# A change to a kernel

A Trainium2 kernel in Tile. Each change is traced through the code before it is run; then its result is given, and at the end why.

## The inputs

From the reference program:

~~~python
D_MODEL = 1024
BATCH = 1
SEQ = 256
DEPTH = 1
HEAD_DIM = 64
NSA_HEADS = D_MODEL // (2 * HEAD_DIM)
NSA_KV_GROUPS = max(1, NSA_HEADS // 4)
NSA_HPG = NSA_HEADS // NSA_KV_GROUPS
NSA_CMP_LEN = 32
NSA_CMP_STRIDE = 16
NSA_CMP_HID = 128
NSA_SEL_BLOCK = 64
NSA_SEL_TOP = 16
NSA_WINDOW = 512
NSA_Q_CHUNK = 64
MOBA_HEADS = D_MODEL // (2 * HEAD_DIM)
MOBA_BLOCK = 256
MOBA_TOP = 3
MOBA_Q_CHUNK = 32
N_EXPERTS = 32
TOP_K = 4
D_FF = 1024
SWIGLU_LIMIT = 7.0
SWIGLU_ALPHA = 1.702
MOE_BLOCK = 128
EPS = 1e-6
NEG = -1e30
FORCE_SCORE = 1e4
NSA_W = NSA_HEADS * HEAD_DIM
NSA_KV_W = NSA_KV_GROUPS * HEAD_DIM
MOBA_W = MOBA_HEADS * HEAD_DIM
MIX_W = NSA_W + MOBA_W
IN_WIDTHS = (NSA_W, NSA_KV_W, NSA_KV_W, NSA_KV_W, NSA_KV_W, NSA_KV_W, NSA_KV_W,
             3 * NSA_HEADS, MOBA_W, MOBA_W, MOBA_W)
IN_W = sum(IN_WIDTHS)
_gather_blocks = jax.vmap(jax.vmap(lambda blocks, idx: blocks[idx]))
DEPTH_2 = 2
N_META = 16
N_MIXERS = 2
SB_HEADS = 16
Q_BLOCK = 128
LRU_BLOCKS = 8
def setup_inputs(seed=0):
    out = dict(first_inputs(seed))
    for name, value in second_inputs(seed + 1).items():
        if name != "x":
            out[name + "_2"] = value
    return out
def setup_inputs(seed=0):
    import zlib
    import numpy as np
    out = dict(_drawn_inputs(seed))
    spreads = {}
    factors = {'ada_b': 2.932,
     'ln1_g': 8.0,
     'ln2_g': 4.435,
     'nsa_q_gain': 8.0,
     'nsa_k_gain': 8.0,
     'nsa_cmp_pos': 3.545,
     'moba_q_gain': 8.0,
     'moba_k_gain': 8.0,
     'router_b': 3.46,
     'exp_b1': 8.0,
     'exp_b2': 42.502,
     'norm_mix_2': 3.074,
     'lru_conv_b_2': 49.584,
     'lru_b_rg_2': 200.0,
     'lru_b_ig_2': 163.539,
     'norm_final_2': 23.533,
     'norm_mlp_2': 6.531}
    for name, (base, spread) in spreads.items():
        noise = np.random.default_rng([zlib.crc32(name.encode()), seed]).standard_normal(out[name].shape)
        drawn = base * np.exp(spread * noise) if base else spread * noise
        out[name] = jnp.asarray(drawn.astype(out[name].dtype))
    for name, factor in factors.items():
        out[name] = (out[name] * factor).astype(out[name].dtype)
    return out
~~~

## The kernel

This version passes the check below. Parts that the changes do not touch are left out, as marked.

~~~python
from contextlib import ExitStack
import numpy as np
import concourse.bass as bass
from concourse import mybir
F32 = mybir.dt.float32
F32R = mybir.dt.float32r
BF16 = mybir.dt.bfloat16
I32 = mybir.dt.int32
U32 = mybir.dt.uint32
AF = mybir.ActivationFunctionType
ALU = mybir.AluOpType
AX = mybir.AxisListType
ET = mybir.EngineType
PSUM = bass.MemoryType.PSUM
NEG = -1.0e30
EPS = 1e-6
S = 256
META = 16
NT = META + S
N_EXP = 32
N_WIDE = 2
N_FIRST = 2
LNEXP = "natural_log_exp_and_others"
def _consts():
    k = np.arange(128)
    a = np.arange(32)
    keep, once = {}, {}
    keep["ident"] = np.eye(128)
    keep["mean"] = np.full((128, 128), 1.0 / 1024)
    sel = np.zeros((128, 48))
# ... lines 31 to 69 left out
    once["keyrow"] = np.tile(ko, (128, 1))
# ... lines 71 to 73 left out
    once["caprow"] = np.tile(np.where(a < N_EXP - N_WIDE, 64.0, 128.0), (128, 1))
# ... lines 75 to 101 left out
    return off, np.ascontiguousarray(np.concatenate(cols, axis=1)), np.ascontiguousarray(x0)
class Stream:
    def __init__(self, nc, raw, spl, depth, ahead, cut):
        self.nc, self.raw, self.spl = nc, raw, spl
        self.items, self.units, self.raws = [], [], []
        self.left, self.tiles, self.done = [], {}, {}
        self.base = self.n_load = self.n_split = self.n_get = self.n_raw = 0
        self.ahead, self.cut = ahead, cut
        self.limit = self.hold = None
        self.bufs = [(lambda: raw.tile([128, 2048], F32, name="wraw", tag="wraw"), None, -1)] * depth
    def widen(self, places, until):
        self.bufs = [(p, until, -1) for p in places] + self.bufs
# ... lines 114 to 138 left out
    def split_to(self, n):
        nc = self.nc
        while self.n_split < min(n, len(self.units) if self.hold is None else self.hold):
            u = self.n_split
            i, view = self.units[u]
            if i >= self.n_load:
                break
            src = view(self.tiles[i])
            w = self.spl.tile([128, 2, 1024], F32R, name="wsp", tag="wsp")
            hi, lo = w[:, 0], w[:, 1]
            sh = src.shape
            hv, lv, lr = hi, lo, hi.bitcast(F32)
            if len(sh) == 3:
                hv, lv, lr = (x.rearrange("p (a b) -> p a b", a=sh[1]) for x in (hv, lv, lr))
            elif len(sh) == 4:
                hv, lv, lr = (x.rearrange("p (a b c) -> p a b c", a=sh[1], b=sh[2]) for x in (hv, lv, lr))
            nc.scalar.copy(out=hv, in_=src)
            e = nc.gpsimd if self.cut[u % len(self.cut)] == "P" else nc.vector
            e.tensor_tensor(out=lv, in0=src, in1=lr, op=ALU.subtract)
            self.done[u] = (hi, lo)
            self.n_split += 1
            self.left[i] -= 1
            if self.left[i] == 0:
                del self.tiles[i]
                self.pump()
# ... lines 164 to 168 left out
    def get_raw(self):
        i = self.raws[self.n_raw]
        self.n_raw += 1
        def used():
            self.left[i] = 0
            del self.tiles[i]
            self.pump()
        return self.tiles[i], used
# ... lines 177 to 190 left out
class Ker:
    def __init__(self, ctx, tc, A, coff, tap=None):
        self.ctx, self.tc, self.nc, self.A = ctx, tc, tc.nc, A
# ... lines 194 to 196 left out
    def pool(self, name, bufs=1, space=None, ctx=None):
# ... lines 198 to 203 left out
    def at(self, n, f):
        while len(self.bg) <= n:
            self.bg.append(lambda: None)
# ... lines 207 to 211 left out
    def later(self, f, now=False):
        self.soon.append(f)
        if now:
            self.flush()
    def flush(self, keep=0):
        while len(self.soon) > keep:
            self.soon.pop(0)()
# ... lines 219 to 221 left out
    def mm3(self, o, wh, wl, xh, xl, first, last):
        mm = self.nc.tensor.matmul
        mm(o, lhsT=wh, rhs=xh, start=first, stop=False)
        mm(o, lhsT=wh, rhs=xl, start=False, stop=False)
        mm(o, lhsT=wl, rhs=xh, start=False, stop=last)
    def rsqrt(self, out, ms, tmp, tmp2, e=None):
        nc = self.nc
        p = out.shape[0]
        v = e or nc.vector
        nc.scalar.activation(out=out, in_=ms, func=AF.Ln, bias=self.eps[:p])
        nc.vector.tensor_scalar(out=tmp2, in0=ms, scalar1=EPS, scalar2=None, op0=ALU.add)
        nc.scalar.activation(out=out, in_=out, func=AF.Exp, scale=-0.5)
        v.tensor_tensor(out=tmp, in0=out, in1=out, op=ALU.mult)
        v.tensor_tensor(out=tmp, in0=tmp, in1=tmp2, op=ALU.mult)
        v.tensor_scalar(out=tmp, in0=tmp, scalar1=-0.5, scalar2=1.5, op0=ALU.mult, op1=ALU.add)
        v.tensor_tensor(out=out, in0=out, in1=tmp, op=ALU.mult)
    def square_in(self, k, src, n):
        nc = self.nc
        if k == 0:
            self.ss = self.ps_m.tile([128, 512], F32, name="ss", tag="ss", bufs=1)
        sq = self.tmp.tile([128, NT], F32, name="sq", tag="sq")
        nc.scalar.activation(out=sq[:, :n], in_=src, func=AF.Square)
        ss = self.ss
        self.later(lambda: nc.tensor.matmul(ss[:, :n], lhsT=self.c("mean"), rhs=sq[:, :n], start=(k == 0), stop=(k == 7)),
                   k == 7)
    def ar(self, tag, shape, dt, name):
        return self.arena.tile(shape, dt, name=name, tag="ar_" + tag)
    def widen(self, tags, until):
        self.st.widen([lambda t=t: self.ar(t, [128, 2048], F32, "wraw_" + t) for t in tags], until)
    def widen_split(self, until):
        st = self.st
        st.widen([lambda: st.spl.tile([128, 2048], F32, name="wraw_s", tag="wsp") for _ in range(5)], until)
    def setup(self):
        nc, A = self.nc, self.A
# ... lines 256 to 262 left out
        def c(name):
            o, n = self.koff[name]
            return self.cst[:, o:o + n]
# ... lines 266 to 268 left out
        self.mod = self.vec[:, o:o + 48]
# ... lines 270 to 275 left out
    def queue_pre(self):
        A, st = self.A, self.st
        ada = A["ada_w"][0]
        def add_ada(s, q):
            st.add([(_v("p (k n) -> p k n", k=2),
                     ada[q * 256:q * 256 + 256, s * 1024:s * 1024 + 1024].rearrange("(k p) n -> p k n", p=128))], ["raw"])
        rest = [(s, q) for s in (2, 4, 3, 5) for q in range(4)]
        def more(n=1):
# ... lines 284 to 293 stand in the diff
            st.add([(lambda t, g=g: t.rearrange("p (k g r) -> p k g r", k=8, g=2)[:, :, g], src[:, :, g, c * 128:c * 128 + 128])
                    for g in range(2)],
                   [lambda t, m=m: t.rearrange("p (k g r) -> p k g r", k=8, g=2)[:, :, :, m * 64:m * 64 + 64]
                    for m in range(2)])
            st.add([(lambda t, b=b: t.rearrange("p (l h) -> p l h", l=16)[64 * b:64 * b + 64],
# ... lines 299 to 317 left out
            st.add([(lambda t, b=b: t.rearrange("p (k n) -> p k n", k=4)[64 * b:64 * b + 64],
                     wo[256 * b:256 * b + 256, cs].rearrange("(k p) n -> p k n", p=64)) for b in range(2)],
                   [lambda t, m=m: t.rearrange("p (k n) -> p k n", k=4)[:, :, m * 256:m * 256 + 256] for m in range(2)])
            more()
# ... lines 322 to 365 stand in the diff
            if not self.side or (self.side[0][0] and st.raws[st.n_raw] not in st.tiles):
                break
            self.side.pop(0)[1]()
    def dense_t(self, m, xh, xl, n, evac, naux=1):
        wh, wl = (x.rearrange("p (k m) -> p k m", k=8) for x in self.st.get())
        ps = self.ps_d.tile([128, 512], F32, name="dps", tag="dps")
# ... lines 372 to 380 left out
    def dense_v(self, xh, xl, evac):
        mm = self.nc.tensor.matmul
        ps = [self.ps_d.tile([128, 512], F32, name="dps", tag="dps") for _ in range(2)]
# ... lines 384 to 397 left out
    def pre(self):
        nc, A, tc = self.nc, self.A, self.tc
        h = self.h
        X = slice(META, NT)
        ident = self.c("ident")
        with ExitStack() as ctx:
            pp = self.pp = self.pool("pre", ctx=ctx)
            self.ps_m = self.pool("ps_m", 1, PSUM, ctx=ctx)
            pa = self.pa = self.pool("ps_a", 1, PSUM, ctx=ctx)
            self.ps_d = self.pool("ps_d", 2, PSUM, ctx=ctx)
            oncet = self.ar("s5", [128, 2048], F32, "once")
            once = oncet[:, 0:A["once"].shape[1]]
            vvt = self.vvt = self.ar("b1", [128, 2048], F32, "vvt")
            self.k0, self.k1 = vvt[:, 1536:2048], oncet[:, 1536:2048]
# ... lines 412 to 418 left out
            def oc(name):
                o, n = self.ooff[name]
                return once[:, o:o + n]
            self.oc = oc
            cond = self.cond = pp.tile([128, 8], F32, name="cond")
# ... lines 424 to 426 left out
            nc.scalar.activation(out=cond, in_=cv, func=AF.Exp, scale=-1.0)
            nc.vector.tensor_scalar(out=cond, in0=cond, scalar1=1.0, scalar2=None, op0=ALU.add)
            nc.vector.reciprocal(out=cond, in_=cond)
            nc.vector.tensor_tensor(out=cond, in0=cond, in1=cv, op=ALU.mult)
            self.spread = self.ar("sg", [32, 16, 64], F32, "spread")
            nc.gpsimd.tensor_copy(out=self.spread, in_=ident[0:32, 0:16].unsqueeze(2).to_broadcast([32, 16, 64]))
            self.identb = self.cp.tile([128, 128], BF16, name="identb")
# ... lines 434 to 487 stand in the diff
            for k in range(8):
                sh = self.mod[:, k:k + 1]
                nc.scalar.activation(out=hh[:, k], in_=xT[:, k], func=AF.Identity, bias=sh)
# ... lines 491 to 499 stand in the diff
            self.route()
    def side_to(self, left):
        while len(self.side) > left:
            self.side.pop(0)[1]()
    def mixer(self, H, L):
# ... lines 505 to 508 left out
        nc, pp, oc, pa = self.nc, self.pp, self.oc, self.pa
        h = self.h
        X = slice(META, NT)
        ident = self.c("ident")
        nop = lambda: None
        zs = [self.ar("r0", [128, 8, S], F32, "z")]
        alibi = self.ar("s6", [128, 8, 384], BF16, "alibi")
        gh = pp.tile([128, 8, 24], F32R, name="gh")
        gl = pp.tile([128, 8, 24], F32R, name="gl")
        self.split(gh, gl, wg)
        w2dd = pp.tile([128, 2, 64], F32, name="w2dd")
        nc.gpsimd.tensor_copy(out=w2dd, in_=w2k[:, 0].unsqueeze(1).to_broadcast([128, 2, 64]))
        gain8 = pp.tile([128, 2], F32, name="gain8")
        for j, nm in enumerate(("nsa_q_gain", "moba_q_gain")):
# ... lines 523 to 533 left out
        def hid_part(i, q):
            def go():
                if q == 0:
                    state["hid"] = *self.st.get_raw(), self.ps_m.tile([128, 512], F32, name="hid", tag="m")
                w1, used, ps = state["hid"]
                w1 = w1.rearrange("p (l h) -> p l h", l=16)
                for l in range(4 * q, 4 * q + 4):
                    nc.tensor.matmul(ps[:, 0:31], lhsT=w1[:, l], rhs=kc[i][:, l], start=(l == 0), stop=(l == 15))
                if q == 3:
                    used()
                    hidden(i, ps)
            return go
        def hidden(i, ps):
            x = pp.tile([128, 2, 16], F32, name=f"hx{i}")
            t = pp.tile([128, 32], F32, name=f"ht{i}")
            e = pp.tile([128, 32], F32, name=f"he{i}")
# ... lines 550 to 563 left out
            hid.append(xf)
        kcbd = pp.tile([128, 32], F32, name="kcbd")
        kr = pp.tile([128, 4, 32], F32, name="kr")
        hd = pp.tile([128, 4, 32], F32, name="hd")
        def ckeys():
            ps = self.ps_m.tile([128, 512], F32, name="kcp", tag="m")
# ... lines 570 to 572 left out
            nc.gpsimd.tensor_copy(out=hd, in_=hid[1].unsqueeze(1).to_broadcast([128, 4, 32]))
            nc.gpsimd.memset(kcbd, 0.0)
        def cnorm():
            ps = self.ps_m.tile([128, 512], F32, name="kcs", tag="m")
# ... lines 577 to 590 left out
        def ev_norm(group, i, n):
            def evac(m, ps):
# ... lines 593 to 597 left out
                sel = oc("hsel")[:, 30 - 2 * i:62 - 2 * i]
# ... lines 599 to 607 left out
        def scaled(group, i, gain):
            def go():
                t = zs[group][:, i]
                ps = self.ps_m.tile([128, 512], F32, name="hb", tag="m")
                nc.tensor.matmul(ps[:, 0:S], lhsT=self.spread[:, 2 * i:2 * i + 2].rearrange("p a b -> p (a b)"),
                                 rhs=state[group, "r"][:, 0], start=True, stop=True)
                nc.vector.scalar_tensor_tensor(out=t, in0=t, scalar=gain, in1=ps[:, 0:S], op0=ALU.mult, op1=ALU.mult)
# ... lines 615 to 680 left out
        def attend(n, t, q, k, v, heads, g, first, last):
            p, pt = aps[:, n % 2], pts[:, n % 2]
            st = {}
            def scores():
# ... lines 685 to 701 left out
                rs = m[:, 2, 0:4].rearrange("p (c a) -> p c a", c=2)
                for a in range(2):
                    for c, (o, n) in enumerate(((0, 128), (128, 256))):
                        nc.scalar.activation(out=p[:, a, o:o + n], in_=sp[:, a, o:o + n], func=AF.Exp,
                                             bias=ng[:, c, a:a + 1], accum_out=rs[:, c, a:a + 1])
            def soft():
                m = st["m"]
                rs = m[:, 2, 0:4].rearrange("p (c a) -> p c a", c=2)
                nc.vector.reciprocal(out=m[:, 2, 0:4], in_=m[:, 2, 0:4])
                if g is not None:
                    nc.vector.tensor_tensor(out=rs, in0=rs, in1=g, op=ALU.mult)
                for a in range(2):
                    for c, (o, n) in enumerate(((0, 128), (128, 256))):
                        nc.vector.tensor_scalar(out=p[:, a, o:o + n], in0=p[:, a, o:o + n], scalar1=rs[:, c, a:a + 1],
                                                scalar2=None, op0=ALU.mult)
            def turn():
                for a in range(2):
                    tp = (self.ps_m if a else pa).tile([128, 512], F32, name="tp", tag="m" if a else "tp")
                    for b in range(3):
                        nc.tensor.transpose(tp[:, b * 128:b * 128 + 128], p[:, a, b * 128:b * 128 + 128], ident)
                    if a:
                        nc.vector.tensor_copy(out=pt[:, a], in_=tp[:, 0:384])
                    else:
                        nc.scalar.copy(out=pt[:, a], in_=tp[:, 0:384])
            def values():
                if first:
                    ots[t] = self.ps_m.tile([128, 512], F32, name="ot", tag="ot", bufs=1)
                ot = ots[t]
                if first == "c":
                    nc.tensor.matmul(ot[:, 0:S], lhsT=vcz[:, t].rearrange("p g d -> p (g d)"), rhs=ptc, start=True, stop=False)
                for b, (o, n, q0) in enumerate(((0, 256, 0), (256, 128, 128))):
                    for a in range(2):
                        nc.tensor.matmul(ot[64 * a:64 * a + 64, q0:S], lhsT=v(a, b), rhs=pt[:, a, o:o + n],
                                         start=(first is True and b == 0), stop=(last and b == 1))
                if last:
                    self.split(self.oh[:, t], self.ol[:, t], ot[:, 0:S])
# ... lines 738 to 740 left out
        for t in range(4):
            hd2 = (t, t + 4)
            ats.append(attend(2 * t, t, qn[:, t], ksel, lambda a, b: vsw[:, b, 64 * a:64 * a + 64], hd2, gate(1, t), "c", False))
            ats.append(attend(2 * t + 1, t, qn[:, t], kwin, lambda a, b: vsw[:, b, 128 + 64 * a:192 + 64 * a], hd2, gate(2, t),
                              None, True))
        for t in range(4):
            ats.append(attend(8 + t, 4 + t, qm[:, t], kmo[:, t],
# ... lines 748 to 750 left out
        for i in range(n + 2):
            if i == 8:
                n_nsa = len(steps)
            if i >= 2:
                steps.append(ats[i - 2][2])
            if i < n:
                steps.append(ats[i][0])
# ... lines 758 to 762 left out
            steps.append(end)
        self.bg = [cvals, cscores, nop, csoft, nop, cturn] + steps[:n_nsa]
        self.st.cut = "P"
# ... lines 766 to 772 left out
        while rest or norms:
            self.bg += rest[:1] + norms[:1]
            rest, norms = rest[1:], norms[1:]
        self.bg += steps[n_nsa + 1:]
        for i in range(2):
# ... lines 778 to 785 stand in the diff
                wh, wl = (x.rearrange("p (k m) -> p k m", k=4) for x in self.st.get())
                for j in range(2):
                    m = 2 * u + j
                    ms = slice(j * 128, j * 128 + 128)
                    ps = self.ps_d.tile([128, 512], F32, name="dps", tag="dps")
# ... lines 791 to 795 left out
                        if k % 2:
                            self.fill()
                    self.aux()
                    nc.vector.scalar_tensor_tensor(out=h[:, m, X], in0=ps[:, :S], scalar=g1[:, m:m + 1], in1=h[:, m, X],
                                                   op0=ALU.mult, op1=ALU.add)
# ... lines 801 to 807 stand in the diff
        self.b1 = self.ar("b1", [64, 2048], F32R, "b1")
        self.route_early()
        self.widen(("r0", "r1", "r2", "r3"), self.post_first)
        self.st.cut = "DP"
        w_out_half(4, self.route_tile)
    def route_early(self):
        nc, A, pp, oc = self.nc, self.A, self.pp, self.oc
        ident = self.c("ident")
        a2 = self.a2 = self.cp.tile([128, 8], F32, name="a2")
        nc.vector.scalar_tensor_tensor(out=a2, in0=self.mod[:, 32:40], scalar=1.0, in1=self.V8("ln2_g"),
# ... lines 818 to 820 left out
        self.rwa = pp.tile([128, 8, 32], F32, name="rwa")
        nc.vector.tensor_tensor(out=self.rwa, in0=rw, in1=a2.unsqueeze(2).to_broadcast([128, 8, 32]), op=ALU.mult)
    def tables(self):
        nc, pp, oc = self.nc, self.pp, self.oc
# ... lines 825 to 828 left out
        self.before, self.onesb = cast("before", BF16, pp), cast("ones", BF16, pp)
# ... lines 830 to 834 left out
    def route_bias(self):
        nc, pp, oc = self.nc, self.pp, self.oc
# ... lines 837 to 839 left out
        nc.vector.tensor_tensor(out=t, in0=rw, in1=self.mod[:, 24:32].unsqueeze(2).to_broadcast([128, 8, 32]), op=ALU.mult)
        u = self.xn[:, 0, 256:288]
        nc.vector.tensor_reduce(out=u, in_=t.rearrange("p k e -> p e k"), axis=AX.X, op=ALU.add)
        nc.vector.scalar_tensor_tensor(out=u[0:32], in0=self.c("ident")[0:32, 0:32], scalar=self.V("rb")[0:32], in1=u[0:32],
                                       op0=ALU.mult, op1=ALU.add)
        self.lgb = pp.tile([128, 32], F32, name="lgbs")
        def spread():
            ps = self.ps_m.tile([128, 512], F32, name="lgb", tag="m")
# ... lines 848 to 850 left out
    def route_tile(self, m):
        nc = self.nc
        x = self.h[:, m, META:NT]
        if m == 0:
            self.ms = self.pp.tile([128, 2, 4], F32, name="ms")
            self.xn = self.ar("s2", [128, 2, 1024], F32, "xn")
            self.lt = self.ps_m.tile([128, 512], F32, name="lt", tag="ss", bufs=1)
            nat = self.pa.tile([128, 2, 512], F32, name="nat", tag="sc")
            self.nat = [[nat[:, 0], nat[:, 1]],
                        [self.pa.tile([128, 512], F32, name="nat", tag="tp"),
                         self.ps_m.tile([128, 512], F32, name="nat", tag="ot", bufs=1)]]
        def products():
# ... lines 863 to 866 left out
            for c in range(2):
                nc.tensor.transpose(self.nat[c][m // 4][:, m % 4 * 128:m % 4 * 128 + 128], x[:, c * 128:c * 128 + 128],
                                    self.c("ident"))
            if m in (3, 6, 7):
                o, n = {3: (0, 512), 6: (0, 384), 7: (384, 128)}[m]
                for c in range(2):
                    nc.scalar.activation(out=self.xn[:, c, 512:512 + n], in_=self.nat[c][m // 4][:, o:o + n], func=AF.Square, scale=2.0 ** -5,
                                         accum_out=self.ms[:, c, m // 3:m // 3 + 1] if m < 7 else self.ms[:, c, 0:1])
        self.later(products, m == 7)
        if m == 4:
            nc.scalar.copy(out=self.b1, in_=self.b1a)
            nc.gpsimd.tensor_tensor(out=self.b1[32:64], in0=self.b1a[32:64], in1=self.b1[32:64].bitcast(F32), op=ALU.subtract)
            self.widen(("s6",), self.known - 8)
        self.aux()
# ... lines 881 to 887 stand in the diff
        h = self.h
        X = slice(META, NT)
        ident = self.c("ident")
        self.widen(("s0",), self.known)
# ... lines 892 to 896 left out
        ms = pp.tile([128, 2], F32, name="mst")
        nc.vector.tensor_reduce(out=ms, in_=self.ms[:, :, 0:3], axis=AX.X, op=ALU.add)
        self.rsqrt(rn[:, 0], ms, rn[:, 1], rn[:, 2])
        lg = pp.tile([128, 2, 32], F32, name="lg")
        for c in range(2):
# ... lines 902 to 907 stand in the diff
        def rows(q, c, e):
            o = slice(q * 512, q * 512 + 512)
            r, hi, lo, x = rn[:, 0, c:c + 1], self.h2h[:, c, o], self.h2l[:, c, o], self.nat[c][q]
            if e is nc.scalar:
                e.activation(out=hi, in_=x, func=AF.Copy, scale=r)
            elif e is nc.vector:
                e.scalar_tensor_tensor(out=lo, in0=x, scalar=r, in1=hi.bitcast(F32), op0=ALU.mult, op1=ALU.subtract)
            else:
                nc.scalar.activation(out=xn[:, c, o], in_=x, func=AF.Copy, scale=r)
# ... lines 917 to 920 left out
        mx = pp.tile([128, 2, 8], F32, name="mx")
        ix = pp.tile([128, 2, 8], U32, name="ix")
        ixf = pp.tile([128, 2, 4], F32, name="ixf")
# ... lines 924 to 926 left out
        sel = pp.tile([128, 2, 32], BF16, name="sel")
# ... lines 928 to 936 left out
        nc.vector.tensor_tensor(out=eq, in0=iota[:, 0:32].unsqueeze(1).to_broadcast([128, 8, 32]),
                                in1=ixf.rearrange("p c j -> p (c j)").unsqueeze(2).to_broadcast([128, 8, 32]), op=ALU.is_equal)
        with nc.allow_low_precision("zeros and ones"):
            nc.vector.tensor_reduce(out=sel, in_=eq.rearrange("p (c j) e -> p c e j", c=2), axis=AX.X, op=ALU.add)
# ... lines 941 to 943 left out
        rk = self.ps_m.tile([128, 512], F32, name="rk", tag="ss", bufs=1)
        mm(rk[0:32, 96:97], lhsT=sel[:, 0], rhs=self.onesb[:, 0:1], start=True, stop=False)
        mm(rk[0:32, 96:97], lhsT=sel[:, 1], rhs=self.onesb[:, 0:1], start=False, stop=True)
        mm(rk[:, 64:96], lhsT=self.onesb, rhs=sel[:, 0], start=True, stop=False)
        mm(rk[:, 64:96], lhsT=self.onesb, rhs=sel[:, 1], start=False, stop=True)
        mm(rk[:, 0:32], lhsT=self.before, rhs=sel[:, 0], start=True, stop=True)
        mm(rk[:, 32:64], lhsT=self.onesb, rhs=sel[:, 0], start=True, stop=False)
        mm(rk[:, 32:64], lhsT=self.before, rhs=sel[:, 1], start=False, stop=True)
        kr = pp.tile([32, 32], F32, name="keyr")
        kc = pp.tile([32, 4], F32, name="keyc")
# ... lines 954 to 957 left out
        slot = pp.tile([128, 2, 32], F32, name="slot")
        nc.vector.scalar_tensor_tensor(out=slot, in0=rk[:, 0:64].rearrange("p (c e) -> p c e", c=2), scalar=1.0, in1=sel,
# ... lines 960 to 962 left out
        nc.vector.tensor_reduce(out=kc[:, 1:2], in_=kr, axis=AX.X, op=ALU.add)
# ... lines 964 to 966 left out
        ids = self.ps_d.tile([128, 512], F32, name="ids", tag="dps")
# ... lines 968 to 970 left out
        tp = self.ps_m.tile([128, 512], F32, name="slt", tag="m")
        for c in range(2):
            nc.tensor.transpose(tp[0:32, c * 128:c * 128 + 128], slot[:, c], ident)
        sT = self.sT = self.k1[0:32]
        nc.vector.tensor_copy(out=sT[:, 0:256], in_=tp[0:32, 0:256])
        ps = self.ps_d.tile([128, 512], F32, name="slp", tag="dps")
# ... lines 977 to 979 left out
        nc.vector.tensor_copy(out=self.slotp, in_=ps[:, 0:64].rearrange("p (c e) -> p c e", c=2))
        self.P2 = mp.tile([64, 32], F32R, name="P2")
        self.e2 = mp.tile([64, 32], F32R, name="e2")
        for j in range(2):
# ... lines 984 to 990 stand in the diff
        r = pool.tile([128, 2], F32, name="gr")
        nc.vector.reciprocal(out=r, in_=self.sm[:, 2:4])
        g = pool.tile([128, 2, 4], F32, name="gn")
        nc.vector.tensor_tensor(out=g, in0=self.g4, in1=r.unsqueeze(2).to_broadcast([128, 2, 4]), op=ALU.mult)
        eg = pool.tile([128, 8, 32], F32, name="geq")
        nc.vector.tensor_tensor(out=eg, in0=self.eq, in1=g.rearrange("p c j -> p (c j)").unsqueeze(2).to_broadcast([128, 8, 32]),
                                op=ALU.mult)
        G = pool.tile([128, 2, 32], F32, name="G")
        nc.vector.tensor_reduce(out=G, in_=eg.rearrange("p (c j) e -> p c e j", c=2), axis=AX.X, op=ALU.add)
        self.tap("G", G)
        return G
    def gates_t(self, G, ps):
        for c in range(2):
            self.nc.tensor.transpose(ps[0:32, c * 128:c * 128 + 128], G[:, c], self.c("ident"))
        return ps[0:32, 0:256]
    def gate_steps(self):
# ... lines 1007 to 1009 left out
        sg0 = self.ar("sg", [32, 512], F32, "sg0")
        gates = []
        def by_token():
            gates.append(self.gates(self.ep))
# ... lines 1014 to 1023 left out
        def bias2(m):
            def go():
                pb = self.pm.tile([128, 512], F32, name="pb", tag="m")
                nc.tensor.matmul(pb[:, 0:S], lhsT=self.b2[:, m * 128:m * 128 + 128], rhs=self.GT, start=True, stop=True)
                nc.vector.scalar_tensor_tensor(out=self.h[:, m, META:NT], in0=pb[:, 0:S], scalar=self.mod[:, 40 + m:41 + m],
                                               in1=self.h[:, m, META:NT], op0=ALU.mult, op1=ALU.add)
            return go
        def beyond():
# ... lines 1032 to 1034 left out
            nc.vector.tensor_reduce(out=kc[:, 0:1], in_=kr, axis=AX.X, op=ALU.add)
            ov = self.ov = mp.tile([32, S], F32, name="ov")
            nc.vector.tensor_scalar(out=ov, in0=self.sT[:, 0:256], scalar1=kc[:, 0:1], scalar2=None, op0=ALU.is_ge)
            nc.vector.tensor_reduce(out=kc[:, 1:2], in_=ov, axis=AX.X, op=ALU.add)
# ... lines 1039 to 1046 left out
    def overflow(self):
        nc, A, tc = self.nc, self.A, self.tc
        h = self.h
        X = slice(META, NT)
        n = nc.values_load(self.nov[0:1, 0:1], min_val=0, max_val=1024, skip_runtime_bounds_check_because="a count of tokens")
        with tc.If(n > 0):
            ep, pm = self.ep, self.pm
            h2 = self.ar("s2", [128, 8, S], F32, "h2")
            xr = self.ar("s1", [128, 2, 1024], F32, "ovr")
            nc.vector.tensor_tensor(out=xr, in0=self.h2h.bitcast(F32), in1=self.h2l.bitcast(F32), op=ALU.add)
            for k in range(8):
                rb = pm.tile([128, 512], F32, name="ovt", tag="m")
                for c in range(2):
                    nc.tensor.transpose(rb[:, c * 128:c * 128 + 128], xr[:, c, k * 128:k * 128 + 128], self.c("ident"))
                nc.scalar.activation(out=h2[:, k], in_=rb[:, 0:S], func=AF.Identity, bias=self.mod[:, 24 + k:25 + k],
                                     scale=self.a2[:, k:k + 1])
# ... lines 1063 to 1106 left out
        A, st = self.A, self.st
        st.hold = len(st.units)
# ... lines 1109 to 1138 left out
    def moe(self):
        nc, tc = self.nc, self.tc
        with ExitStack() as ctx:
# ... lines 1142 to 1152 left out
            for i in range(n + 1):
                if i < n:
# ... lines 1155 to 1163 left out
                    first, second = self.act_steps(self.jobs[i], ctxs[i])
# ... lines 1165 to 1181 left out
    def gather(self, gi):
# ... lines 1183 to 1187 left out
        sel = self.ep.tile([128, 2, 256], F32R, name="S", tag="S")
# ... lines 1189 to 1196 left out
        def tile(k):
            def go():
                g = self.pm.tile([128, 512], F32, name="gp", tag="m")[:, 0:tot]
                ks = slice(k * 128, k * 128 + 128)
                for i, x in enumerate((self.h2h, self.h2l)):
                    for c in range(2):
                        nc.tensor.matmul(g, lhsT=x[:, c, ks], rhs=sel[:, c, 0:tot], start=(i == c == 0), stop=(i == c == 1))
                nc.vector.tensor_scalar(out=xs[:, k, 0:tot], in0=g, scalar1=self.a2[:, k:k + 1],
                                        scalar2=self.mod[:, 24 + k:25 + k], op0=ALU.mult, op1=ALU.add)
            return go
# ... lines 1207 to 1235 left out
    def act_steps(self, job, c):
# ... lines 1237 to 1245 left out
        def fold(*ns):
            def go():
                os = [(g, l)[n // 2][R, (n % 2) * 512:(n % 2) * 512 + 512] for n in ns]
                for n, o in zip(ns, os):
                    nc.scalar.copy(out=o, in_=u[n][64:128])
                for n, o in zip(ns, os):
                    nc.vector.tensor_tensor(out=o, in0=u[n][R], in1=o, op=ALU.add)
# ... lines 1253 to 1265 left out
            st = c["st"] = ep.tile([128, S], F32R, name="st", tag="st", bufs=2)
# ... lines 1267 to 1273 left out
        def turn(q):
            def go():
                if q == 0:
                    c["at"] = self.ar("b1" if job is self.jobs[-1] else "s6", [128, 8, 128], F32, "at")
                n = 8 if C == 64 else 4
                t = self.pm.tile([128, 512], F32, name="at_ps", tag="m")
                for k in range(n):
                    kk = q * n + k
                    nc.tensor.transpose(t[:, k * C:k * C + C], l[R, kk * 128:kk * 128 + 128], self.c("ident")[R, R])
                tv = t.rearrange("p (k s) -> p k s", k=n)
                nc.scalar.copy(out=c["at"][:, q * n:q * n + n, 0:C], in_=tv)
# ... lines 1285 to 1294 left out
    def mm2(self, job, c):
# ... lines 1296 to 1304 left out
        at = c["at"]
        mm = nc.tensor.matmul
        for q in range(4):
            w, used = self.st.get_raw()
# ... lines 1309 to 1324 left out
        st = c["st"]
        h = self.h
        def combine(q):
            def go():
                if job is self.jobs[-1] and q == 2:
                    ps = self.pu.tile([128, 2, 512], F32, name="cb", tag="y")[:, 0]
                else:
                    ps = self.pm.tile([128, 512], F32, name="cb", tag="m")
                for m2 in range(2):
                    m = 2 * q + m2
                    o = ps[:, m2 * 256:m2 * 256 + 256]
                    mm(o, lhsT=yh[:, m * 128:m * 128 + 128], rhs=st, start=True, stop=False)
                    mm(o, lhsT=yl[:, m * 128:m * 128 + 128], rhs=st, start=False, stop=True)
                for m2 in range(2):
                    m = 2 * q + m2
                    o = ps[:, m2 * 256:m2 * 256 + 256]
                    nc.vector.scalar_tensor_tensor(out=h[:, m, META:NT], in0=o, scalar=self.mod[:, 40 + m:41 + m],
                                                   in1=h[:, m, META:NT], op0=ALU.mult, op1=ALU.add)
# ... lines 1343 to 1345 left out
        A, st = self.A, self.st
# ... lines 1347 to 1368 left out
    def post(self):
        nc = self.nc
        A = self.A
# ... lines 1372 to 1378 left out
    def norm_in(self, name, j, n, by_token=False):
# ... lines 1380 to 1382 left out
        self.ss = self.ps_m.tile([128, 512], F32, name="ss", tag="ss", bufs=1)
        ss, sums = self.ss, []
        pend = []
        def norm(k, src, part=None):
# ... lines 1387 to 1404 left out
            if part == 1:
# ... lines 1406 to 1410 left out
                acc = sums[0]
# ... lines 1412 to 1416 left out
            else:
                acc = self.pc.tile([128, NT], F32, name="sq", tag="nsum", bufs=2)[:, :n]
# ... lines 1419 to 1425 left out
            def total():
                if not by_token:
                    nc.tensor.matmul(ss[:, :n], lhsT=mean, rhs=acc, start=True, stop=True)
                    return
                for c in range(2):
                    nc.tensor.matmul(ss[:, c:c + 1], lhsT=acc[:, c * 128:c * 128 + 128], rhs=mean[:, 0:1], start=True,
                                     stop=True)
# ... lines 1433 to 1435 left out
    def factors(self, n, power):
        nc = self.nc
        rs = self.pc.tile([128, NT], F32, name="rs")[:, :n]
# ... lines 1439 to 1441 left out
    def dense(self, tiles, n, evac, start=None, x=None, at=(0, 5), hold=False):
        hi, lo = x or (self.hi, self.lo)
        held = None
        if x:
            tiles = list(tiles)
            two = [([w.rearrange("p (k m) -> p k m", k=8) for w in self.st.get()],
                    self.ps_d.tile([128, 512], F32, name="dps", tag="dps")) for _ in range(2)]
# ... lines 1449 to 1457 left out
            ps = self.ps_d.tile([128, 512], F32, name="dps", tag="dps")
# ... lines 1459 to 1476 left out
            ps = [self.ps_d.tile([128, 512], F32, name="dps", tag="dps") for _ in range(2)]
# ... lines 1478 to 1492 left out
                ps = self.ps_d.tile([128, 512], F32, name="dps", tag="dps")
# ... lines 1494 to 1501 left out
    def sb_steps(self, t):
# ... lines 1503 to 1505 left out
        st = {}
        mm = nc.tensor.matmul
        parts = {"b": ([128, 2, 128], 128), "a": ([128, 2, 256], 128), "m": ([128, NT], 32)}
# ... lines 1509 to 1517 left out
            nc.tensor.transpose(tr[:, 0:128], vT[:, META:META + 128], self.c("ident"))
            nc.tensor.transpose(tr[:, 128:256], vT[:, META + 128:NT], self.c("ident"))
# ... lines 1520 to 1523 left out
        def bank(x):
            shape, p = parts[x]
            z = self.ps_o.tile(shape, F32, name="z" + x, tag="z" + x, bufs=1)
            z = st["z" + x] = z[:p]
            st["f" + x] = z if x == "m" else z.rearrange("p a b -> p (a b)")
            return z
# ... lines 1530 to 1602 left out
        def values():
            v, wa, wb, wm = st["v"], st["wa"], st["wb"], st["wm"]
            ot = self.ps_m.tile([128, 512], F32, name="ot", tag="ss", bufs=1)[:, 0:NT]
# ... lines 1606 to 1658 left out
                    nc.vector.scalar_tensor_tensor(out=qT, in0=ps, scalar=0.125, in1=f["rs"], op0=ALU.mult, op1=ALU.mult)
# ... lines 1660 to 1666 left out
                    nc.vector.tensor_tensor(out=x, in0=ps, in1=f["rs"], op=ALU.mult)
# ... lines 1668 to 1755 left out
                nc.vector.tensor_tensor(out=r[:, 3:3 + NT], in0=ps, in1=f["rs"], op=ALU.mult)
# ... lines 1757 to 1790 left out
                nc.vector.tensor_tensor(out=gt[:, m], in0=ps[:, META:NT], in1=f["rs"][:, META:NT], op=ALU.mult)
# ... lines 1792 to 1818 left out
        self.mlp(h, 1, META, S, last=True)
# ... lines 1820 to 1829 left out
        ps = [ps_f.tile([128, 512], F32, name=f"f{i}", bufs=1) for i in range(4)]
# ... lines 1831 to 1872 left out
def build(ctx, tc, A, coff, tap=None, stages=("pre", "moe", "post")):
# ... lines 1874 to 1877 left out
        K.st = Stream(nc, K.pool("raw", 4), K.pool("spl", 5), 4, 4, "PPD")
# ... lines 1879 to 1891 left out
def kernel(**inputs):
# ... lines 1893 to 1897 left out
    (koff, keep), (ooff, once) = _consts()
# ... lines 1899 to 1901 left out
    arrays, A = {}, {}
    for name, a in list(inputs.items()) + [("keep", keep), ("once", once), ("vecs", vecs), ("x0", x0)]:
        a = np.ascontiguousarray(a)
        arrays[f"in_{name}"] = a
        A[name] = nc.dram_tensor(f"in_{name}", a.shape, mybir.dt.from_np(a.dtype), kind="ExternalInput").ap()
    A["out"] = nc.dram_tensor("out_0", (1, S, 1024), F32, kind="ExternalOutput").ap()
# ... lines 1908 to 1912 left out
~~~

## The check

Each version is built for the chip and then run in the instruction-level simulator with its race detector on. The run must end, and the outputs must be finite and agree with the reference within bounds. A version can fail by a data race, a semaphore race, a deadlock, NaN or inf, wrong values, a read of memory that it has not written, or a refusal by the build. The simulator fills memory that was never written with NaN and refuses most reads of bytes that still belong to an earlier tile. Tile gives a tile its slot at its first write; tiles of one tag take their slots in the order in which the code first writes them, while other ready work may be reordered; a deadlock over slots is found when the kernel is built.

## Change 1, to the kernel above

~~~diff
--- before.py
+++ after.py
@@ -284,10 +284,11 @@
             for _ in range(n):
                 add_ada(*rest.pop(0))
         w = A["w_in"][0]
-        for s in (1, 0):
-            for q in range(4):
-                add_ada(s, q)
+        for q in range(4):
+            add_ada(1, q)
         add_cols(st, w, 512, 256)
+        for q in range(4):
+            add_ada(0, q)
         cw = A["nsa_cmp_w1"][0]
         for c in range(2):
             src = w[:, 0:512].rearrange("(k p) (g r) -> p k g r", p=128, g=2)
@@ -322,44 +323,38 @@
         for c in range(2):
             add_half(st, wo[:, c * 512:c * 512 + 512], 512, 512)
         more(len(rest))
-    def ada(self, s, acc, pool, tag, first=0):
+    def ada(self, s, pool, tag, whole=False):
         nc = self.nc
-        accs = [acc]
-        def part(k):
+        st, parts = {}, []
+        def part(q):
             def go():
-                if k % 2 == 0:
-                    self.ada_t = self.st.get_raw()
-                t, used = self.ada_t
-                w = t[:, (k % 2) * 1024:(k % 2) * 1024 + 1024]
-                if k in (1, 3, 5) and self.mid is not None:
-                    b, t = self.mid[:, 0], self.mid[:, 1]
-                    nc.scalar.activation(out=t if len(accs) > 1 else b, in_=w, func=AF.Copy, scale=self.cond[:, k:k + 1])
-                    if len(accs) > 1:
-                        nc.gpsimd.tensor_tensor(out=b, in0=b, in1=t, op=ALU.add)
-                    else:
-                        accs.append(b)
-                elif k == first:
-                    nc.vector.tensor_scalar(out=acc, in0=w, scalar1=self.cond[:, k:k + 1], scalar2=None, op0=ALU.mult)
-                else:
-                    nc.vector.scalar_tensor_tensor(out=acc, in0=w, scalar=self.cond[:, k:k + 1], in1=acc,
-                                                   op0=ALU.mult, op1=ALU.add)
-                if k % 2:
-                    used()
+                t, used = self.st.get_raw()
+                if q == 0 or not whole:
+                    st["ps"] = pool.tile([128, 512], F32, name="adap", tag=tag)
+                ps = st["ps"][:, 0:256]
+                for i in range(2):
+                    c = self.cond[:, 2 * q + i:2 * q + i + 1].to_broadcast([128, 32])
+                    for j in range(4):
+                        o = i * 1024 + j * 256
+                        nc.tensor.matmul(ps[32 * j:32 * j + 32], lhsT=c, rhs=t[:, o:o + 256],
+                                         start=(i == 0 and (q == 0 or not whole)), stop=(i == 1 and (q == 3 or not whole)))
+                used()
+                if whole and q < 3:
+                    return
+                x = self.acc[:, s % 2, q]
+                nc.vector.tensor_copy(out=x, in_=ps)
+                parts.append(x)
             return go
-        def total(i):
-            def go():
-                ps = pool.tile([128, 512], F32, name="adat", tag=tag)
-                if len(accs) > 1:
-                    nc.vector.tensor_tensor(out=acc, in0=acc, in1=accs.pop(), op=ALU.add)
-                for m in range(4):
-                    nc.tensor.transpose(ps[:, m * 128:m * 128 + 128], acc[:, i * 512 + m * 128:i * 512 + m * 128 + 128],
-                                        self.c("ident"))
-                t = self.pp.tile([128, 4], F32, name="adas", tag="adas", bufs=2)
-                nc.vector.tensor_reduce(out=t, in_=ps.rearrange("p (m n) -> p m n", m=4), axis=AX.X, op=ALU.add)
-                m4 = self.mod[:, 8 * s + 4 * i:8 * s + 4 * i + 4]
-                nc.vector.tensor_tensor(out=m4, in0=t, in1=m4, op=ALU.add)
-            return go
-        return [part(k) for k in range(8)] + [total(i) for i in range(2)]
+        def total():
+            ps = pool.tile([128, 512], F32, name="adat", tag=tag)
+            sel = self.c("ident").rearrange("p (j a) -> p j a", j=4)[:, :, 0]
+            for b in range(2):
+                for i, x in enumerate(parts):
+                    nc.tensor.matmul(ps[:, 4 * b:4 * b + 4], lhsT=x[:, b * 128:b * 128 + 128], rhs=sel, start=(i == 0),
+                                     stop=(i == len(parts) - 1))
+            m8 = self.mod[:, 8 * s:8 * s + 8].rearrange("p (j b) -> p b j", b=2)
+            nc.vector.tensor_tensor(out=m8, in0=ps[:, 0:8].rearrange("p (b j) -> p b j", b=2), in1=m8, op=ALU.add)
+        return [part(q) for q in range(4)] + [total]
     def aux(self, n=1):
         st = self.st
         for _ in range(n):
@@ -434,54 +429,25 @@
             nc.gpsimd.tensor_copy(out=self.identb, in_=ident)
             for k in range(8):
                 self.square_in(k, h[:, k, X], S)
-            self.mid = None
-            acc2 = self.ar("s4", [128, 2, 1024], F32, "acc")
-            acc = [acc2[:, i] for i in range(2)]
-            s1, s0 = self.ada(1, acc[0], self.ps_d, "dps"), self.ada(0, acc[1], self.ps_d, "dps", 2)
-            mid = [self.ar("s6", [128, 1024], F32, "mid"), vvt[:, 0:1024]]
-            def by_scalar(k):
-                def go():
-                    if k == 0:
-                        self.ada_t = self.st.get_raw()
-                    t, used = self.ada_t
-                    nc.scalar.activation(out=mid[k], in_=t[:, k * 1024:k * 1024 + 1024], func=AF.Copy, scale=self.cond[:, k:k + 1])
-                    if k:
-                        used()
-                        nc.gpsimd.tensor_tensor(out=mid[0], in0=mid[0], in1=mid[1], op=ALU.add)
-                return go
-            s0 = [by_scalar(0), by_scalar(1)] + s0[2:]
-            for f in s1[0:4]:
-                f()
+            self.acc = self.ar("s4", [128, 2, 4, 256], F32, "acc")
+            s1, s0 = self.ada(1, pa, "tp", True), self.ada(0, self.ps_m, "ot", True)
             rs = pp.tile([128, 3, S], F32, name="rs1", tag="hr")
-            self.rsqrt(rs[:, 0], self.ss[:, :S], rs[:, 1], rs[:, 2], nc.gpsimd)
+            self.rsqrt(rs[:, 0], self.ss[:, :S], rs[:, 1], rs[:, 2])
             xT = self.ar("s1", [128, 8, S], F32, "xs1")
             for k in range(8):
-                nc.gpsimd.tensor_tensor(out=xT[:, k], in0=h[:, k, X], in1=rs[:, 0], op=ALU.mult)
-            for f in s1[4:]:
+                nc.vector.tensor_tensor(out=xT[:, k], in0=h[:, k, X], in1=rs[:, 0], op=ALU.mult)
+            for f in s1:
                 f()
+            nc.sync.dma_start(out=once, in_=A["once"])
             a1 = pp.tile([128, 8], F32, name="a1")
             nc.vector.scalar_tensor_tensor(out=a1, in0=self.mod[:, 8:16], scalar=1.0, in1=self.V8("ln1_g"),
                                            op0=ALU.add, op1=ALU.mult)
-            for f in s0[0:2]:
-                f()
             for k in range(8):
                 nc.scalar.activation(out=xT[:, k], in_=xT[:, k], func=AF.Copy, scale=a1[:, k:k + 1])
-            for f in s0[2:4]:
-                f()
-            nc.vector.tensor_tensor(out=acc[1], in0=acc[1], in1=mid[0], op=ALU.add)
-            for f in s0[4:6]:
-                f()
-            nc.sync.dma_start(out=once, in_=A["once"])
-            self.st.split_to(1)
-            t, used = self.st.get_raw()
-            for i in range(2):
-                for k in (6, 7):
-                    a = acc[1][:, i * 512:i * 512 + 512]
-                    o = (k - 6) * 1024 + i * 512
-                    nc.vector.scalar_tensor_tensor(out=a, in0=t[:, o:o + 512], scalar=self.cond[:, k:k + 1], in1=a,
-                                                   op0=ALU.mult, op1=ALU.add)
-            used()
-            for f in s0[8:]:
+            self.st.cut = "D"
+            self.st.split_to(2)
+            self.st.cut = "PPD"
+            for f in s0:
                 f()
             hh = self.ar("s2", [128, 8, S], F32R, "hh")
             hl = self.ar("s3", [128, 8, S], F32R, "hl")
@@ -491,9 +457,8 @@
                 nc.vector.scalar_tensor_tensor(out=hl[:, k], in0=xT[:, k], scalar=sh, in1=hh[:, k].bitcast(F32),
                                                op0=ALU.add, op1=ALU.subtract)
             self.side = []
-            for s, a in ((2, 0), (4, 1), (3, 0), (5, 1)):
-                self.side += [(k in (0, 2, 4, 6), f) for k, f in enumerate(self.ada(s, acc[a], self.ps_m, "m"))]
-            self.side.insert(-2, (False, lambda: None))
+            for s in (2, 4, 3, 5):
+                self.side += [(k < 4, f) for k, f in enumerate(self.ada(s, self.ps_m, "m"))]
             self.mixer(lambda k: hh[:, k], lambda k: hl[:, k])
             self.tap("oh", self.oh)
             self.tap("x1T", h)
@@ -778,8 +743,7 @@
             self.dense_v(H, L, lambda c, ps, i=i: nc.scalar.copy(out=vm[:, c, i * 256:i * 256 + 256], in_=ps))
         while state.get("done", -1) < 3:
             self.fill()
-        self.mid = self.ar("s3", [128, 2, 1024], F32, "mid2")
-        self.side_to(28)
+        self.side_to(15)
         g1 = self.mod[:, 16:24]
         def w_out_half(t0, after):
             for u in range(4):
@@ -801,7 +765,7 @@
                     after(m)
         w_out_half(0, lambda m: None)
         self.fill(len(self.bg))
-        self.side_to(21)
+        self.side_to(10)
         self.b1a = self.ar("s6", [64, 2048], F32, "b1a")
         for j in range(2):
             nc.sync.dma_start(out=self.b1a[32 * j:32 * j + 32], in_=self.A["exp_b1"][0])
@@ -881,7 +845,7 @@
         if m > 3:
             self.st.cut = "P"
         if m == 5:
-            self.side_to(11)
+            self.side_to(5)
             self.route_bias()
     def route(self):
         nc, A, tc, pp, oc = self.nc, self.A, self.tc, self.pp, self.oc
@@ -902,6 +866,7 @@
             nc.vector.scalar_tensor_tensor(out=lg[:, c], in0=self.lt[:, 32 * c:32 * c + 32], scalar=rn[:, 0, c:c + 1],
                                            in1=self.lgb, op0=ALU.mult, op1=ALU.add)
         self.tap("lg", lg)
+        self.side_to(0)
         self.h2h = self.ar("s3", [128, 2, 1024], F32R, "h2h")
         self.h2l = self.ar("s4", [128, 2, 1024], F32R, "h2l")
         xn = self.xn
@@ -984,7 +949,6 @@
             js = slice(32 * j, 32 * j + 32)
             nc.gpsimd.tensor_copy(out=self.P2[js], in_=P)
             nc.gpsimd.tensor_copy(out=self.e2[js], in_=ident[js, js])
-        self.side_to(0)
         self.st.limit = None
     def gates(self, pool):
         nc = self.nc
~~~

### Trace

1. Hunks in order.
 - `queue_pre`: loads become four s=1 tiles, `add_cols(st, w, 512, 256)`, then four s=0 tiles.
 - `ada`: rewritten as matmuls into a PSUM tile `adap`, a copy into `self.acc[:, s % 2, q]`, and one `total` with selector matmuls.
 - `pre`: `acc2`, `mid`, `by_scalar` go. `self.acc` takes arena tag s4. s1 uses `pa` tag "tp", s0 uses `ps_m` tag "ot". Some gpsimd work moves to vector, the `once` DMA moves up, and `split_to(2)` runs under cut "D".
 - `self.side`: 20 items instead of 41, on `ps_m` tag "m".
 - `side_to` marks: 28, 21, 11 become 15, 10, 5. `mid2` on s3 goes. `side_to(0)` moves ahead of `h2h`/`h2l`.

2. Raw stream order. Items 0-3 are s=1, item 4 is w_in columns 512-767, items 5-8 are s=0. The column item is [128, 8, 256], which at `dense_t`'s k=8, m=128 is two units. Seven buffers hold items 0-6 first. Each `used()` in s1 pumps, so 7-10 are loaded after s1. `split_to(2)` splits units 0 and 1, `left[4]` reaches 0, and `pump` can load item 11. s0 then finds 5, 6, 7, 8. `add_cols` and the pump body are left out. Among raws the order is still s=1, s=0, then the rest, so `get_raw` hands over matching tiles.

3. Indices of `part`. Row q*256 + i*128 + p lies at `t[p, i*1024 + n]`, and the scale is `cond[:, 2*q+i]`. For q=0, i=0, j=0: columns 0:256 go to partitions 0-31. Middle, q=2, i=1, j=2: cond column 5, t columns 1536:1792, partitions 64-95. Last, q=3, i=1, j=3: cond column 7, t columns 1792:2048, partitions 96-127. Each of 32 equal rows holds sum over 128 k of cond*w, which is the old product summed across partitions.

4. Legality. `lhsT` is [128,1] broadcast to [128,32] in F32, with rhs F32 256 wide. Output starts are 0, 32, 64, 96, the column positions that the Trainium skill's TensorE page lists. All four use K=128, so no different row tiles meet in one bank. The output is 1 KiB per partition, inside one bank. The read-out is by VectorE, which may read PSUM.

5. Do four open groups in one bank clear each other? `start` is set at i=0 (q=0 when whole) for j=0,1,2,3, and i=1 then accumulates. The skill's PSUM page says that `first_mm` clears the bank only on the quadrants written, each output here being exactly one quadrant. For s1 whole, quadrant 0 gets its start at q=0, seven additions, and its stop at q=3, i=1. No other matmul enters that slot before `tensor_copy`. All 128 partitions by 256 columns are written before the copy, so nothing unwritten is read. The suspicion closes.

6. `total`. `sel` is ident columns 0, 32, 64, 96. Output `ps[p, 4b+j]` = x[32j, 128b+p], which is model column 256j+128b+p, hence m = 2j+b. `m8` is rearranged "(j b) -> p b j" with b=2, element (b,j) being mod column 8s+2j+b. They agree. For b=0 the group ends before b=1's start clears bits, and finished data stay. With whole, `parts` has one entry; otherwise four, all added. Only one operand is in PSUM; `m8` is updated in place over the same addresses, element for element.

7. PSUM slots. Tags "tp", "ot" and "m" already exist with one buffer, so no bank is added. For s1, `adat` follows `adap` on "tp"; `adap` is last read by the copy, on which `adat`'s matmul depends anyway. No cycle.

8. Could "m" deadlock, now that every part takes it? `hid` holds "m" from q=0 to `hidden` after q=3, and an `aux` may put an `adap` between them. `adap` then waits for `hid` to be released, but the later `hid` matmuls need only `kc` and their own raw tile, never `adap`; other ready work may go ahead of the blocked write. `hb`, `kcp`, `tp` and the like are released without any ada value. `lgb` needs mod 24:32, finished by earlier "m" tiles. No release depends on a later tile of the tag.

9. Does the faster popping take a wrong raw tile? The `aux` test is unchanged, and the call sites that order it against the `hid` raws are mostly left out. The queue adds the compression tiles before the visible `more()`, and the passing code already needs `aux` not to overtake them; a first popped item called `get_raw` there as well. Where `aux` is called relative to `hid` is not fully printed, so a small doubt stays.

10. `side_to` counts. Per s there are four parts plus one total. `side_to(15)` runs s=2 before `g1` (mod 16:24). `side_to(10)` runs s=4 before `route_early` reads mod 32:40. `side_to(5)` runs s=3 before `route_bias` reads mod 24:32. `side_to(0)` runs s=5 before the MoE reads mod 40:48. Everything ahead of the s=5 tiles in the queue is consumed by then, so each `used()` lets the next load go.

11. Arena. `self.acc` is 2*4*256*4 = 8192 bytes, the s4 size of [128, 2048] F32. Order of s: 2 (half 0), 4 (half 0), 3 (half 1), 5 (half 1). s=4 part 0 overwrites s=2 part 0 only after s=2's total read it, an ordering Tile tracks. The last reader, s=5's total, is traced before `h2l` first writes s4, which closes the stale-tile question. s3 passes from `hl` to `h2h` directly. s6 loses `mid` ahead of `alibi`, and vvt[:, 0:1024] loses only a scratch use.

12. Removed waits and moved work. `once` into s5 is DMA'd earlier, and its readers depend on the tile. `rsqrt` with no `e` keeps all its steps on vector and scalar. Under cut "D" the subtract runs on vector and reads SBUF. `xT` is scaled by `a1` after s1's total, and `hh` reads mod 0:8 after s0's total. No printed line still names `mid`, `acc2` or `ada_t`.

13. Weighing. The riskiest new access is the set of interleaved accumulations in four quadrants of one bank, closed by the per-quadrant clear; next is tag "m" with one buffer, closed by the absence of a backward dependency. What remains is the unprinted stream pacing. The forecast is that the version passes.

Verdict before the run: it passes the check (chance of passing: 80 in 100).

### Result

The version deadlocked.

~~~text
DeadlockException: Deadlock detected!
Tile adap_470 (needed by I-471, InstMatmult from kernel.py::339) is waiting for a slot of tag 'm' of pool 'ps_m' (bufs=1); all of that tag's slots are held by hid_465.
Tile wraw_513 (needed by I-514, InstDMACopy from kernel.py::136) is waiting for a slot of tag 'wraw' (without tag= or offset=, a tile's tag is its name) of pool 'raw' (bufs=4); all of that tag's slots are held by wraw_240, wraw_431, wraw_433, wraw_511.
If the tiles on a line above must be live at the same time, raise bufs= for their tag or give some of them another tag.
  line 1872, in kernel: with _tile.TileContext(nc) as tc:
~~~

## Trying a fix

`adap_470`, first written by I-471, waits for the one slot of tag `m`, which `hid_465` holds. `hid_part(0)` opens `hid`, and its four matmuls fit I-466 to I-469. The `adap` follows at once, likely popped by an `aux`, before the matmuls of q=1 to 3 and before `hidden` can release the bank. Evidently the scheduler did not finish `hid` first. `wraw_513` starves with all four `wraw` slots held. The line that set it off is the `pool.tile` now in every `part`. `hid` and `adap` need different banks. Tag `ot` is free between the shift products and the first `values`; `ss`, `tp`, `sc` or `dps` for `adap` would meet long-held tiles later. No other printed `m` tile spans steps.

~~~diff
--- before.py
+++ after.py
@@ -500,5 +500,5 @@
             def go():
                 if q == 0:
-                    state["hid"] = *self.st.get_raw(), self.ps_m.tile([128, 512], F32, name="hid", tag="m")
+                    state["hid"] = *self.st.get_raw(), self.ps_m.tile([128, 512], F32, name="hid", tag="ot", bufs=1)
                 w1, used, ps = state["hid"]
                 w1 = w1.rearrange("p (l h) -> p l h", l=16)
~~~

With `hid` in `ot`, each `adap` on `m` finds a slot that is released within its own step, and `wraw_513` can follow. No bank is added. The first `ots` tile needs the compressed keys, so it should come after both `hid` tiles. The risk is a left-out tile on `ot` in the same span; the head sums likely avoid it, as attention holds `ot` while they run. Left-out stream pacing and other long-lived `m` tiles remain doubtful. Chance of passing: 70 in 100.

The patched version passed the check.

The pass confirms that moving `hid` to `ot` cures the fault for the check and keeps every line of the change; the patched version was not run on a chip. The reuse of `ot` orders `hid` only against that tag's tiles. "`hid_part(0)`" should read q=0 of `hid_part(i, q)`, with i not shown. "need different banks" is too strong: keeping side parts out while `hid` is open was untried. The `aux` placement and a free `ot` were guesses at left-out lines. That `wraw_513` starves because of `adap_470` is an inference.

## Why change 1 failed

The rule comes from the code and the message: a demand for a tag whose only slot is held across separate pieces waits for the holder's release, and the build fails if that release cannot be scheduled while the demand waits. Before the change the parts accumulated in SBUF, and only the two `total` items of each ten took "m". What kept the remaining products of `hid`, or the reads in `hidden`, from going first is not printed.

On a chip. The build stops while the instructions are being ordered, so no program exists and nothing reaches a chip.

The trace in hindsight. Step 8 found the exact place: "an `aux` may put an `adap` between them". It then closed it with "other ready work may go ahead of the blocked write", taking that permission as a guarantee. The printed code already showed a tile open over four pieces, a tag with one buffer, and a side queue whose parts now all demand that tag.

Step 7's "No cycle" is said of s1 on "tp" and stands; the patched version keeps s1 there and s0 on "ot". Step 8's closing "No release depends on a later tile of the tag" was not established by the printed lines. Step 13 repeats the error as "absence of a backward dependency". Step 10's "each `used()` lets the next load go" assumes that the products that read each raw tile can run, which does not hold for a part whose `adap` is blocked. Step 9 was right to doubt where `aux` falls relative to `hid`. No second fault showed.

To carry over. When interleaved work moves onto a single-buffer tag, check for any tile of that tag held open across the pieces between which it can be inserted. Do not close that case on the scheduler's freedom to reorder without checking that no `manual_schedule` region or added dependency fixes the order.
